# A change to a kernel

A Trainium2 kernel in raw Bass. Each change is traced through the code before it is run; then its result is given, and at the end why.

## The inputs

From the reference program:

~~~python
D_MODEL = 1024
BATCH = 1
SEQ = 256
DEPTH = 2
PLE_DIM = 256
HEAD_DIM = 128
MIX_WIDTH = D_MODEL
N_HEADS_A = MIX_WIDTH // (2 * HEAD_DIM)
A_QK_DIM = HEAD_DIM // 2
A_V_DIM = HEAD_DIM
N_HEADS_B = MIX_WIDTH // (2 * HEAD_DIM)
N_HEADS_C = MIX_WIDTH // HEAD_DIM
ROPE_THETA = 500000.0
ROPE_FRACTION = 4
QBLK = 128
DILATED_PATTERNS = ((128, 1), (512, 4), (2048, 16))
FORGET_BIAS_INIT = 2.0
RMS_EPS = 1e-6
N_EVEN = (DEPTH + 1) // 2
N_ODD = DEPTH // 2
A_QK_WIDTH = N_HEADS_A * 2 * A_QK_DIM
A_V_WIDTH = N_HEADS_A * A_V_DIM
B_WIDTH = N_HEADS_B * HEAD_DIM
EVEN_IN = 2 * A_QK_WIDTH + A_V_WIDTH + 3 * B_WIDTH + N_HEADS_B + MIX_WIDTH
ODD_IN = 4 * MIX_WIDTH
GRID_W = 64
CTX_LEN = 256
HEAD_DIM_2 = 64
A_HEADS = (D_MODEL // HEAD_DIM_2) // 2
A_KV_HEADS = 2
A_WIDTH = A_HEADS * HEAD_DIM_2
B_HEADS = (D_MODEL // HEAD_DIM_2) // 2
B_WIDTH_2 = B_HEADS * HEAD_DIM_2
DECAY_LORA = 64
ICLR_LORA = 64
GATE_LORA = 128
C_HEADS = D_MODEL // HEAD_DIM_2
C_KV_HEADS = 4
def setup_inputs(seed=0):
    out = dict(first_inputs(seed))
    for name, value in second_inputs(seed + 1).items():
        if name != "x":
            out[name + "_2"] = value
    return out
def setup_inputs(seed=0):
    import zlib
    import numpy as np
    out = dict(_drawn_inputs(seed))
    spreads = {}
    factors = {'norm_g': 4.308,
     'b_forget': 64.0,
     'qn_a': 8.0,
     'kn_a': 8.0,
     'qn_b': 8.0,
     'kn_b': 8.0,
     'lam_q1': 8.0,
     'lam_q2': 2.767,
     'subln_g': 8.0,
     'qn_c': 8.0,
     'kn_c': 8.0,
     'b_mod_2': 11.476,
     'q_gain_2': 64.0,
     'k_gain_2': 64.0,
     'rwkv_w2_2': 5.659,
     'rwkv_a0_2': 3.381,
     'rwkv_a2_2': 2.744,
     'rwkv_k_k_2': 64.0,
     'rwkv_k_a_2': 59.576,
     'rwkv_gn_w_2': 64.0,
     'rwkv_gn_b_2': 64.0,
     'sink_2': 177.449,
     'ctx_2': 5.187,
     'c_ctx_2': 5.608,
     'ffn_in_2': 4.73,
     'ffn_out_2': 4.756,
     'rwkv_r_k_2': 8.0,
     'odd_w_in_2': 8.0,
     'odd_w_out_2': 8.0}
    for name, (base, spread) in spreads.items():
        noise = np.random.default_rng([zlib.crc32(name.encode()), seed]).standard_normal(out[name].shape)
        drawn = base * np.exp(spread * noise) if base else spread * noise
        out[name] = __import__('jax').numpy.asarray(drawn.astype(out[name].dtype))
    for name, factor in factors.items():
        out[name] = (out[name] * factor).astype(out[name].dtype)
    return out
~~~

## The kernel

This version passes the check below. Parts that the changes do not touch are left out, as marked.

~~~python
from contextlib import ExitStack
import numpy as np
import concourse.bass as bass
from concourse import mybir
ALU = mybir.AluOpType
ACT = mybir.ActivationFunctionType
F32 = mybir.dt.float32
F32R = mybir.dt.float32r
I32 = mybir.dt.int32
AX_X = mybir.AxisListType.X
P = 128
D = 1024
KC = D // P
SEQ = 256
CTX = 256
TOK = SEQ + CTX
COLS = 256
TILE = KC * COLS
RING = 3
BANKS = 8
# ... lines 21 to 23 left out
D_FF = 2816
FFC = D_FF // P
C = 64
EPS = 1e-6
# ... lines 28 to 32 left out
LEVELS = 6
# ... lines 34 to 36 left out
    def __init__(self, scores, parts, outs, dst, bufs, mask=None, mask_at=0, sink=None, pad=None, minus=False):
        self.scores, self.parts, self.outs, self.dst, self.bufs = scores, parts, outs, dst, bufs
        self.mask, self.mask_at, self.sink, self.pad, self.minus = mask, mask_at, sink, pad, minus
        self.width = sum(width for _, _, width, _ in scores)
# ... lines 41 to 93 left out
        later, earlier = (b, a) if direction == 0 else (a, b)
# ... lines 95 to 118 left out
    "window": 4 * SEQ, "pad_log": 2, "sel": 4 * SEQ, "wkv_masks": 2 * N_MASKS * C, "eye64": C, "reset": TOK,
}
# ... lines 121 to 127 stand in the diff
def columns(widths):
    at, out = 0, {}
# ... lines 130 to 134 left out
    for layer in range(2):
# ... lines 136 to 175 left out
        self.slot, self.taken = 0, 0
# ... lines 177 to 182 left out
FF_OUT_PARTS = [(0, 8), (8, 8), (16, 6)]
# ... lines 184 to 189 left out
    halves = [("v", tile, m, j) for j, tile in enumerate(mixer["v"]) for m in range(2)]
# ... lines 191 to 203 left out
        for what, later in (("rope", 12), ("stat", 10), ("root", 11), ("square", 9)):
# ... lines 205 to 225 left out
    for at, item in enumerate(main + [("none", 0)]):
        yield item
        for what, later in places:
# ... lines 229 to 238 left out
        self.flat, self.tok, self.gain, self.dim, self.scale, self.rope = flat, tok, gain, dim, scale, rope
# ... lines 240 to 251 left out
        for kind, tile, m, _ in mixer_halves(layer):
# ... lines 253 to 275 left out
        self.kind, self.tile, self.m, self.k0, self.nk, self.c = kind, tile, m, k0, nk, c
def ffn_halves(order, n):
    halves = []
    for at, (name, which, j) in enumerate(order):
# ... lines 280 to 287 left out
    halves = []
    for name, j in BLENDS[layer]:
        at = order.index((name, 0, j))
# ... lines 291 to 300 left out
    at = order.index(("w_out_2e", 0, 0))
# ... lines 302 to 305 left out
    def next(self):
        self.n += 1
        return (self.n - 1) % BANKS, (self.n - 1) // BANKS
# ... lines 309 to 312 left out
        before = self.seen.get(name, 0)
        self.seen[name] = before + more
        return before
def build(nc, ins, out):
    order = weight_order()
    with ExitStack() as ctx:
        def sb(name, shape, dt=F32, stack=ctx):
            return stack.enter_context(nc.sbuf_tensor(name, shape, dt))
        sems = {}
        def sem(name):
            if name not in sems:
                sems[name] = ctx.enter_context(nc.semaphore(name))
            return sems[name]
        psum = [ctx.enter_context(nc.psum_tensor(f"bank{b}", [P, 512], F32)) for b in range(BANKS)]
        bank_full = [sem(f"bank_full{b}") for b in range(BANKS)]
        bank_free = [sem(f"bank_free{b}") for b in range(BANKS)]
        slot_loaded = [sem(f"slot_loaded{r}") for r in range(RING)]
        x = sb("x", [P, KC, TOK])
        with ExitStack() as own:
            hn = sb("hn", [P, KC, TOK], F32, own)
        w_hi = sb("w_hi", [P, SPLITS, KC, P], F32R)
        w_lo = sb("w_lo", [P, SPLITS, KC, P], F32R)
        ring = [sb(f"ring{r}", [P, TILE]) for r in range(RING)]
# ... lines 336 to 341 left out
        c_silu = sb("c_silu", [P, 2, D])
        rstd = sb("rstd", [P, TOK])
# ... lines 344 to 346 left out
        ms2 = sb("ms2", [P, 2, TOK])
# ... lines 348 to 355 left out
        def param(name, k=0, n=1):
            a, _ = par_at[name]
            return par[:, a + k:a + k + n]
# ... lines 359 to 391 left out
        ph5 = phase("ffn", {n: ([P, k, TOK], F32R) for n, k in (("x_hi", KC), ("x_lo", KC), ("h_hi", FFC), ("h_lo", FFC))})
# ... lines 393 to 395 left out
        parts_of = [blend_halves(order, layer) for layer in range(2)]
        parts_out = out_halves(order)
        def split_half(n):
            if n < SPLITS:
                chunks = slice(FFC - 2 * (SPLITS - n), FFC - 2 * (SPLITS - n) + 2)
                return [ph5[name][:, chunks, :].rearrange("p c (k m) -> p (c k) m", m=P) for name in ("h_hi", "h_lo")]
            return w_hi[:, n % SPLITS], w_lo[:, n % SPLITS]
        def last_half(n):
            s = n % LAST_SPLITS
            return [ph5[name][:, 4 * s:4 * s + 4, SEQ:TOK].rearrange("p c (k m) -> p c k m", m=P) for name in ("h_hi", "h_lo")]
        def mixed_half(layer):
            return lambda n: (mixed[layer]["w_hi"][:, n % SPLITS], mixed[layer]["w_lo"][:, n % SPLITS])
# ... lines 408 to 652 left out
        def _(pool):
# ... lines 654 to 661 left out
        def _(pe):
            turns, tally = Turns(), Tally()
            tile_no = [0]
# ... lines 665 to 670 left out
            def take_bank():
                b, use = turns.next()
                if use:
                    pe.wait_ge(bank_free[b], use)
                return psum[b], bank_full[b]
            done_tiles, last_product = [0], [0]
            def take_tile():
                n = tile_no[0]
                tile_no[0] += 1
                if done_tiles[0]:
                    b, use = last_product[0] % BANKS, last_product[0] // BANKS
                    pe.wait_ge(bank_full[b], use + 1)
                    pe.nop().then_inc(sem("tile_used"), done_tiles[0])
                    done_tiles[0] = 0
                pe.wait_ge(slot_loaded[n % RING], 16 * (n // RING + 1))
                return ring[n % RING]
            def release_tile():
                done_tiles[0] += 1
                last_product[0] = turns.n - 1
            def first(mm):
                if done_tiles[0]:
                    mm.then_inc(sem("tile_used"), done_tiles[0])
                    done_tiles[0] = 0
            def start():
# ... lines 695 to 697 left out
            def sum_squares(c, tok):
                if c == 0:
                    sums.append(take_bank())
                    sums_base[0] = tally("squares", KC)
                bank, full = sums[-1]
                pe.wait_ge(sem("squares"), sums_base[0] + c + 1)
                mm = pe.matmul(bank[:, 0:tok], ones, squares[c % 4][:, 0:tok], start=c == 0, stop=c == KC - 1)
                if c < 4:
                    mm.then_inc(sem("square_taken"), 1)
                elif c == KC - 1:
                    mm.then_inc(full, 1)
            sums, sums_base = [], [0]
# ... lines 710 to 719 left out
            def wait_normed(kc):
                pe.wait_ge(sem("normed"), tally.seen.get("normed", 0) - KC + kc + 1)
# ... lines 722 to 724 left out
            def project(name, layer, tok):
                o = ph4["o"] if layer else ph2["o"]
                for c in range(KC):
                    m = c % 2
# ... lines 729 to 735 stand in the diff
                            first(mm)
# ... lines 737 to 747 stand in the diff
                    pe.wait_ge(sem("w_split"), b_w + c + 1)
                    tile_no[0] = h.tile + 1
                    if h.m == 1:
# ... lines 751 to 757 stand in the diff
                        mm = pe.matmul(bank[:, 0:tok], high[:, kc, :], hi, start=kc == 0, stop=False)
                        if kc == 0:
                            first(mm)
                        mm = pe.matmul(bank[:, 0:tok], high[:, kc, :], lo, start=False, stop=False)
                        if kc == 0 and c > 0:
# ... lines 763 to 773 stand in the diff
                steps = blend_steps(layer)
# ... lines 775 to 785 stand in the diff
                    high, low = mixed_half(layer)(n)
                    for kc in range(KC):
                        wait_normed(kc)
                        hi, lo = mixed[layer]["x_hi"][:, kc, :], mixed[layer]["x_lo"][:, kc, :]
# ... lines 790 to 792 left out
                        mm = pe.matmul(bank[:, :], high[:, kc, :], lo, start=False, stop=False)
                        if kc == 0 and n > 0:
                            mm.then_inc(sem("w_used"), 1)
# ... lines 796 to 828 stand in the diff
                        norms(what, i)
                    elif what == "unit":
                        if i < len(units):
                            pe.wait_ge(sem("heads_roped"), b_r + blend_needs(layer, i))
                        if i == 3:
                            b, use = held["v"]
                            pe.wait_ge(bank_free[b], use + 1)
# ... lines 836 to 856 left out
            def attention(us):
                n = len(us)
                b_p, b_t = tally("p_ready", n), tally("pT_ready", n)
                def step(i):
                    if i < n:
                        u = us[i]
                        bank, full = take_bank()
                        at = 0
# ... lines 865 to 941 left out
            def leave(layer):
# ... lines 943 to 972 left out
                for c in range(KC):
# ... lines 974 to 977 left out
                    for kc in range(KC):
                        if c == 0:
                            b, use = added[kc]
                            pe.wait_ge(bank_free[b], use + 1)
# ... lines 982 to 988 left out
                    if c >= 2:
                        sum_squares(c - 2, (SEQ, TOK)[layer])
                for c in (KC - 2, KC - 1):
                    sum_squares(c, (SEQ, TOK)[layer])
# ... lines 993 to 999 stand in the diff
                        release_tile()
                    if h.kind != "out" or h.k0 == 0:
                        if h.kind == "out" and h.m == 1:
                            second = take_bank()
                        else:
                            bank, full = take_bank()
                            if h.kind == "out":
# ... lines 1007 to 1025 stand in the diff
                        mm = pe.matmul(bank[:, 0:tok], w_high, lo, start=False, stop=False)
                        if kc == 0 and n > 0:
                            mm.then_inc(sem("w_used"), 1)
# ... lines 1029 to 1043 stand in the diff
                def rates(w, d, part):
                    rows, cols = by_head(d), (slice(0, TOK), half_cols[1], half_cols[0])[part]
                    for m in range(4):
# ... lines 1047 to 1059 left out
                def read(what, hf, g):
# ... lines 1061 to 1225 left out
        def _(act):
# ... lines 1227 to 1229 left out
            def link(ins):
                chain[0] += 1
                ins.then_inc(sem("act_step"), 1)
                act.wait_ge(sem("act_step"), chain[0])
            def full_bank():
                b, use = turns.next()
                act.wait_ge(bank_full[b], use + 1)
                return psum[b], bank_free[b]
            def wait_read(free):
                act.wait_ge(free, (turns.n - 1) // BANKS + 1)
            def start():
# ... lines 1241 to 1243 left out
                act.wait_ge(sem("params_in"), 16)
                bank, free = full_bank()
                nc.scalar.activation(lam[:, 2:4], bank[:, 0:2], ACT.Exp).then_inc(free, 1)
                other_table()
                act.wait_ge(sem("c_in"), 16)
                nc.scalar.activation(c_silu[:], c_silu[:], ACT.Silu).then_inc(sem("c_silu_ready"), 1)
# ... lines 1250 to 1256 stand in the diff
            def project_parts(tok):
                used = tally("w_used", KC - 1)
                act.dma_start(c_silu[:], ins["c"]).then_inc(sem("c_in"), 16)
                split_high(parts_out, 0, used, mixed_half(0), 0)
                for kc in range(KC):
                    nc.scalar.activation(ph2["x_hi"][:, kc, 0:tok], ph2["o"][:, kc, 0:tok], ACT.Copy).then_inc(sem("o_hi_ready"), 1)
                split_high(parts_out, 1, used, mixed_half(0), 0)
                came = []
                for c in range(KC):
# ... lines 1266 to 1272 stand in the diff
                        act.wait_ge(bank_free[b], use + 1)
                        square(c - 1, tok)
# ... lines 1275 to 1283 stand in the diff
                norms, (scores, _) = head_norms(blend_steps(layer)), attention(units)
                def dense(n):
# ... lines 1286 to 1292 left out
                    if layer:
                        nc.scalar.activation(ph4["q"][:, h.c, :], bank[:, :], ACT.Copy,
                                             scale=1.0 if h.c >= 8 else 0.125).then_inc(free, 1)
# ... lines 1296 to 1298 left out
                def values():
                    for half in range(2 if layer else 1):
                        bank, free = full_bank()
                        v = ph4["v"][:, 2 * half:2 * half + 2, :] if layer else ph2["v"][:, :, :]
                        nc.scalar.activation(v.rearrange("p t c -> p (t c)"), bank[:, :], ACT.Copy).then_inc(free, 1)
# ... lines 1304 to 1332 left out
            def exp_and_ln():
                if table[0] != "natural_log_exp_and_others":
                    table[0] = "natural_log_exp_and_others"
# ... lines 1336 to 1342 stand in the diff
                link(nc.scalar.activation(r, v, ACT.Ln))
                nc.scalar.activation(r, r, ACT.Exp, scale=-0.5).then_inc(sem("root_ready"), 1)
            def square(c, tok):
                if c >= 4:
                    act.wait_ge(sem("square_taken"), taken[0] + c - 3)
# ... lines 1348 to 1350 left out
            taken = [0]
            def split_high(halves, n, used, place=split_half, private=SPLITS):
                h = halves[n]
                act.wait_ge(slot_loaded[h.tile % RING], 16 * (h.tile // RING + 1))
                if n >= SPLITS + private:
                    act.wait_ge(sem("w_used"), used + n - SPLITS + 1)
                nc.scalar.activation(place(n)[0][:, 0:h.nk, :], raw_half(h), ACT.Copy).then_inc(sem("w_hi_ready"), 1)
            def split_high_last(halves, n, used):
                h = halves[n]
                act.wait_ge(slot_loaded[h.tile % RING], 16 * (h.tile // RING + 1))
                if n >= LAST_SPLITS:
                    act.wait_ge(sem("w_used"), used + n - LAST_SPLITS + 1)
                nc.scalar.activation(last_half(n)[0][:, 0:h.nk // 2], raw_last(h), ACT.Copy).then_inc(sem("w_hi_ready"), 1)
            def norm_stage(kind, which, tok, summed):
                exp_and_ln()
                if not summed:
# ... lines 1367 to 1373 stand in the diff
                            split_high_last(halves_of[3], n, 0)
                        else:
# ... lines 1376 to 1382 stand in the diff
                    for kc in range(KC):
                        act.wait_ge(sem("x_scaled"), b + kc + 1)
                        for k in range(tok // SEQ):
                            cols = slice(k * SEQ, (k + 1) * SEQ)
                            last = nc.scalar.activation(hn[:, kc, cols], hn[:, kc, cols], ACT.Identity,
                                                        scale=modv[:, layer, v + 1, kc, k:k + 1],
                                                        bias=modv[:, layer, v, kc, k:k + 1])
                        link(last)
                        x_hi = (ph5 if kind == "split" else mixed[layer])["x_hi"]
                        nc.scalar.activation(x_hi[:, kc, 0:tok], hn[:, kc, 0:tok], ACT.Copy).then_inc(sem("x_hi_ready"), 1)
# ... lines 1393 to 1408 left out
            def attention(us):
# ... lines 1410 to 1412 left out
                def step(i):
# ... lines 1414 to 1421 left out
                    if i < n:
# ... lines 1423 to 1425 left out
                        for k in range(u.parts):
                            last = nc.scalar.activation(u.bufs["p"][:, i % 3, k * w:(k + 1) * w], psum[b][:, k * w:(k + 1) * w], ACT.Exp,
# ... lines 1428 to 1500 left out
            def leave(layer):
# ... lines 1502 to 1508 left out
                def embedded(c):
                    act.wait_ge(sem("x_embedded"), b_x + c + 1)
                    if c >= 4:
                        act.wait_ge(sem("square_taken"), taken[0] + c - 3)
# ... lines 1513 to 1515 left out
                    nc.scalar.activation(squares[c % 4][:, 0:SEQ], hn[:, c, 0:SEQ], ACT.Square).then_inc(sem("squares"), 1)
                    if c == KC - 1:
# ... lines 1518 to 1528 stand in the diff
            def ffn(layer, which, tok):
                halves = halves_of[2 * layer + which]
# ... lines 1531 to 1533 left out
                def updated(h):
                    b, use = pair_of[h.c // 2][h.m]
                    act.wait_ge(bank_free[b], use + 1)
                    square(h.c, tok)
                pair_of = {}
                for n, h in enumerate(halves):
# ... lines 1540 to 1544 left out
                    if h.kind == "gate":
                        bank, free = full_bank()
                        nc.scalar.activation(ffn_gate[:, h.c % 2, 0:tok], bank[:, 0:tok], ACT.Silu).then_inc(sem("gate_ready"), 1)
                        act.wait_ge(sem("gate_ready"), b_g + h.c + 1)
                        act.nop().then_inc(free, 1)
                    elif h.kind == "up":
                        turns.next()
                        act.wait_ge(sem("product_ready"), b_p + h.c + 1)
                        nc.scalar.activation(ph5["h_hi"][:, h.c, 0:tok], ffn_hidden[:, h.c % 2, 0:tok],
                                             ACT.Copy).then_inc(sem("hidden_hi"), 1)
# ... lines 1555 to 1561 stand in the diff
                        updated(before)
                updated(h)
            def load_two():
                act.dma_start(ph2["const"][:], ins["two"]).then_inc(sem("two_in"), 16)
                act.dma_start(ph2["small"][:], ins["small_two"]).then_inc(sem("two_in"), 16)
            def load_window():
                act.dma_start(ph4["const"][:], ins["win"]).then_inc(sem("window_in"), 16)
            def recurrence():
                def rates(w, d, part):
                    other_table()
                    for m in range(4):
                        bank, free = full_bank()
                        if w == "w2" and d == 0:
                            last = nc.scalar.activation(ph3["lw"][:, m, :], bank[:, :], ACT.Sigmoid, bias=param("w0", m))
                        elif w == "w2":
                            for hf in (1, 0):
                                last = nc.scalar.activation(sig1[hf][:, m, :], bank[:, half_cols[hf]], ACT.Sigmoid, bias=param("w0", 4 + m))
                        else:
                            hf = 2 - part
                            last = nc.scalar.activation(rate[d][hf][:, m, :], bank[:, half_cols[hf]], ACT.Sigmoid, bias=param("a0", 4 * d + m))
# ... lines 1582 to 1601 left out
                def read(what, hf, g):
# ... lines 1603 to 1687 left out
        def _(dve):
# ... lines 1689 to 1691 left out
            def link(ins):
                chain[0] += 1
                ins.then_inc(sem("dve_step"), 1)
                dve.wait_ge(sem("dve_step"), chain[0])
            def full_bank():
                b, use = turns.next()
                dve.wait_ge(bank_full[b], use + 1)
                return psum[b], bank_free[b]
# ... lines 1700 to 1707 left out
                        dve.wait_ge(sem("c_silu_ready"), 2 if t else 1)
# ... lines 1709 to 1725 left out
            def start():
# ... lines 1727 to 1729 left out
                dve.wait_ge(bank_free[b], use + 1)
                link(V.tensor_tensor(lam[:, 4:5], lam[:, 3:4], lam[:, 2:3], ALU.subtract))
                link(V.tensor_scalar(lam[:, 5:6], lam[:, 4:5], -LAM_INIT, None, ALU.add))
                for k, (name, by) in enumerate((("qn_a", 64 ** -0.5), ("qn_b", 128 ** -0.5), ("qn_c", 128 ** -0.5),
                                                ("q_gain", 64 ** -0.5), ("subln", 1.0 - LAM_INIT))):
                    link(V.tensor_scalar(gains[:, k:k + 1], param(name), by, None, ALU.mult))
# ... lines 1736 to 1754 stand in the diff
            sums = []
            split_base = [0]
            def split_low(halves, n, place=split_half):
                h = halves[n]
                if n == 0:
                    split_base[0] = tally("w_hi_ready", len(halves))
                dve.wait_ge(sem("w_hi_ready"), split_base[0] + n + 1)
                high, low = place(n)
                V.tensor_tensor(low[:, 0:h.nk, :], raw_half(h), high[:, 0:h.nk, :].bitcast(F32),
                                ALU.subtract).then_inc(sem("w_split"), 1)
            def split_low_last(halves, n):
# ... lines 1766 to 1769 left out
                high, low = last_half(n)
                V.tensor_tensor(low[:, 0:h.nk // 2], raw_last(h), high[:, 0:h.nk // 2].bitcast(F32),
                                ALU.subtract).then_inc(sem("w_split"), 1)
            def norm(kind, which, tok, summed=None):
# ... lines 1774 to 1787 stand in the diff
                    to = ph5 if kind == "split" else mixed[which[0]]
                    V.tensor_tensor(to["x_lo"][:, kc, 0:tok], hn[:, kc, 0:tok], to["x_hi"][:, kc, 0:tok].bitcast(F32),
                                    ALU.subtract).then_inc(sem("normed"), 1)
# ... lines 1791 to 1806 stand in the diff
                b3 = bank[:, :].rearrange("p (s t) -> p s t", s=2)
                d3 = rec_chunks[c].rearrange("p (s t) -> p s t", s=2)
# ... lines 1809 to 1811 left out
                V.scalar_tensor_tensor(d3[:, :, 0:SEQ - 1], b3[:, :, 1:SEQ], param("mu", 15 + c),
                                       d3[:, :, 0:SEQ - 1], ALU.mult, ALU.add).then_inc(free, 1)
# ... lines 1814 to 1824 left out
                    V.tensor_tensor(ph2["x_lo"][:, kc, 0:tok], ph2["o"][:, kc, 0:tok], ph2["x_hi"][:, kc, 0:tok].bitcast(F32),
                                    ALU.subtract).then_inc(sem("o_split"), 1)
# ... lines 1827 to 1834 left out
            def blend(layer):
# ... lines 1836 to 1838 left out
                for what, i in blend_order(layer):
# ... lines 1840 to 1846 left out
                    elif what == "values":
                        for half in range(2 if layer else 1):
                            turns.next()
# ... lines 1850 to 1855 stand in the diff
                parts = [(0, slice(0, SEQ)), (1, slice(SEQ, TOK))][:tok // SEQ]
                for k, cols in parts:
                    last = V.scalar_tensor_tensor(x[:, c, cols], bank[:, cols], modv[:, layer, v, c, k:k + 1],
                                                  x[:, c, cols], ALU.mult, ALU.add)
                last.then_inc(free, 1)
# ... lines 1861 to 2028 left out
            def ffn(layer, which, tok):
# ... lines 2030 to 2035 left out
                for n, h in enumerate(halves):
# ... lines 2037 to 2050 left out
                    elif h.kind == "up":
# ... lines 2052 to 2056 left out
                        dve.nop().then_inc(free, 1)
                    else:
# ... lines 2059 to 2062 left out
                        if h.k0 + h.nk == FFC:
                            b, use = pair[h.m]
# ... lines 2065 to 2076 stand in the diff
                def sums(d, hf, n):
                    cols = half_cols[hf]
                    inc, exc, sig = (ph3["rt"][:, :, cols], ph3["kt"][:, :, cols], ph3["lw"][:, :, cols]) if d == 0 else (inc1, exc1, sig1[hf])
# ... lines 2080 to 2082 left out
                    elif d == 0:
                        link(V.tensor_tensor(exc, inc, sig, ALU.subtract))
                        dve.nop().then_inc(sem("logs"), 1)
# ... lines 2086 to 2113 left out
                def bonus_in(hf):
                    cols = half_cols[hf]
                    for m in range(4):
                        last = V.scalar_tensor_tensor(bonus_of[hf][:, m, :], ph3["r"][:, m, cols], param("r_k", m), ph3["k"][:, m, cols],
# ... lines 2118 to 2249 left out
def _cols(v):
    return np.asarray(v).reshape(-1, P).T
# ... lines 2252 to 2258 left out
def _by_head(order, width=64):
    return np.concatenate([np.arange(h * width, (h + 1) * width) for h in order])
def _lay_out(i):
# ... lines 2262 to 2276 left out
    for n, (name, a, j) in enumerate(order):
# ... lines 2278 to 2283 left out
        elif name == "ffn_out":
            k0, nk = FF_OUT_PARTS[j[0]]
# ... lines 2286 to 2294 left out
    params = {
# ... lines 2296 to 2300 left out
        "b_mod": _cols(f["b_mod_2"].reshape(-1)), "mu": _cols(f["rwkv_mu_2"][0].reshape(-1)),
        "w0": _cols(f["rwkv_w0_2"][0].reshape(-1)), "a0": _cols(f["rwkv_a0_2"][0].reshape(-1)),
# ... lines 2303 to 2309 stand in the diff
    small_one += [_feature_major(f["p"][k, 0]).reshape(P, -1) for k in range(2)]
    small_two = [f["rwkv_w2_2"][0].reshape(P, -1), f["rwkv_a2_2"][0].reshape(P, -1), f["rwkv_g2_2"][0]]
# ... lines 2312 to 2334 left out
~~~

## The check

Each version is built for the chip and then run in the instruction-level simulator with its race detector on. The run must end, and the outputs must be finite and agree with the reference within bounds. A version can fail by a data race, a semaphore race, a deadlock, NaN or inf, wrong values, a read of memory that it has not written, or a refusal by the build. The simulator fills memory that was never written with NaN and refuses most reads of bytes that still belong to an earlier tile.

## Change 1, to the kernel above

~~~diff
--- before.py
+++ after.py
@@ -121,7 +121,7 @@
 PARAMS = {
     "norm_g": 16, "qn_a": 1, "kn_a": 1, "qn_b": 1, "kn_b": 1, "qn_c": 1, "kn_c": 1, "subln": 1,
     "lam": 4, "b_forget": 1, "b_mod": 144, "mu": 30, "w0": 8, "a0": 8, "k_k": 4, "k_a": 4,
-    "r_k": 4, "gn_w": 4, "gn_b": 4, "q_gain": 1, "k_gain": 1, "sink": 16, "final": 8,
+    "r_k": 4, "gn_w": 4, "gn_b": 4, "q_gain": 1, "k_gain": 1, "sink": 16, "final": 8, "eps": 1,
 }
 SMALL_ONE = {"w_f": KC * 4, "p0": 2 * SEQ, "p1": 2 * SEQ}
 SMALL_TWO = {"w2": 512, "a2": 512, "g2": 512}
@@ -729,7 +729,12 @@
                     if m == 0:
                         w = take_tile()
                     bank, full = take_bank()
+                    if m == 1 and c > 1:
+                        sum_squares(c - 3, tok)
+                        sum_squares(c - 2, tok)
                     for kc in range(KC):
+                        if c == KC - 1 and kc == KC - 2:
+                            sum_squares(KC - 2, tok)
                         mm = pe.matmul(bank[:, 0:tok], w[:, kc * COLS + m * P:kc * COLS + (m + 1) * P],
                                        o[:, kc, 0:tok], start=kc == 0, stop=kc == KC - 1)
                         if kc == 0:
@@ -737,11 +742,7 @@
                     mm.then_inc(full, 1)
                     if m == 1:
                         release_tile()
-                        if c > 1:
-                            sum_squares(c - 3, tok)
-                            sum_squares(c - 2, tok)
-                for c in (KC - 2, KC - 1):
-                    sum_squares(c, tok)
+                sum_squares(KC - 1, tok)
             def project_parts(tok):
                 b_w, b_o = tally("w_split", KC), tally("o_split", KC)
                 for c, h in enumerate(parts_out):
@@ -751,7 +752,12 @@
                         release_tile()
                     bank, full = take_bank()
                     high, low = mixed_half(0)(c)
+                    if h.m == 1 and c > 1:
+                        sum_squares(c - 3, tok)
+                        sum_squares(c - 2, tok)
                     for kc in range(KC):
+                        if c == KC - 1 and kc == KC - 2:
+                            sum_squares(KC - 2, tok)
                         if c == 0:
                             pe.wait_ge(sem("o_split"), b_o + kc + 1)
                         hi, lo = ph2["x_hi"][:, kc, 0:tok], ph2["x_lo"][:, kc, 0:tok]
@@ -763,11 +769,7 @@
                             mm.then_inc(sem("w_used"), 1)
                         mm = pe.matmul(bank[:, 0:tok], low[:, kc, :], hi, start=False, stop=kc == KC - 1)
                     mm.then_inc(full, 1)
-                    if h.m == 1 and c > 1:
-                        sum_squares(c - 3, tok)
-                        sum_squares(c - 2, tok)
-                for c in (KC - 2, KC - 1):
-                    sum_squares(c, tok)
+                sum_squares(KC - 1, tok)
             def blend(layer):
                 halves, units = parts_of[layer], blend_units(layer)
                 b_w = tally("w_split", len(halves))
@@ -775,11 +777,33 @@
                 norms, scores = head_norms(steps), attention(units)
                 b_r = tally("heads_roped", sum(st.rope is not None for st in steps))
                 held = {}
+                def k_and_values():
+                    pe.wait_ge(sem("w_split"), b_w + 1)
+                    tile_no[0] = halves[0].tile + 1
+                    w = ring[halves[0].tile % RING]
+                    high, low = mixed_half(layer)(0)
+                    (bank, full), (v_bank, v_full) = take_bank(), take_bank()
+                    held["v"] = (turns.n - 1) % BANKS, (turns.n - 1) // BANKS
+                    for kc in range(KC):
+                        wait_normed(kc)
+                        hi, lo = mixed[layer]["x_hi"][:, kc, :], mixed[layer]["x_lo"][:, kc, :]
+                        mm = pe.matmul(bank[:, :], high[:, kc, :], hi, start=kc == 0, stop=False)
+                        if kc == 0:
+                            first(mm)
+                        pe.matmul(bank[:, :], high[:, kc, :], lo, start=False, stop=False)
+                        mm = pe.matmul(bank[:, :], low[:, kc, :], hi, start=False, stop=kc == KC - 1)
+                        if kc == KC - 1:
+                            mm.then_inc(full, 1)
+                        for t in range(4):
+                            mm = pe.matmul(v_bank[:, t * P:(t + 1) * P], hn[:, kc, t * P:(t + 1) * P], w[:, kc * COLS + P:(kc + 1) * COLS],
+                                           start=kc == 0 and t == 0, stop=kc == KC - 1, skip_group_check=True)
+                    mm.then_inc(v_full, 1)
+                    release_tile()
                 def dense(n):
                     h = halves[n]
                     pe.wait_ge(sem("w_split"), b_w + n + 1)
                     tile_no[0] = h.tile + 1
-                    if h.kind != "k" and (h is halves[-1] or halves[n + 1].tile != h.tile):
+                    if (h is halves[-1] or halves[n + 1].tile != h.tile):
                         release_tile()
                     bank, full = take_bank()
                     held[h.kind, h.c] = (turns.n - 1) % BANKS, (turns.n - 1) // BANKS
@@ -796,33 +820,32 @@
                         mm = pe.matmul(bank[:, :], low[:, kc, :], hi, start=False, stop=kc == KC - 1)
                     mm.then_inc(full, 1)
                 def values():
-                    if layer:
-                        w, c0, width = take_tile(), 0, COLS
-                    else:
-                        at = halves[0].tile
-                        pe.wait_ge(slot_loaded[at % RING], 16 * (at // RING + 1))
-                        w, c0, width = ring[at % RING], P, P
-                    per_bank = 512 // width
-                    for t in range(4):
-                        if t % per_bank == 0:
-                            bank, full = take_bank()
-                            held["v"] = (turns.n - 1) % BANKS, (turns.n - 1) // BANKS
-                        to = bank[:, t % per_bank * width:(t % per_bank + 1) * width]
-                        for kc in range(KC):
-                            wait_normed(kc)
-                            mm = pe.matmul(to, hn[:, kc, t * P:(t + 1) * P],
-                                           w[:, kc * COLS + c0:kc * COLS + c0 + width], start=kc == 0, stop=kc == KC - 1)
+                    w = take_tile()
+                    taken = [take_bank() for _ in range(2)]
+                    held["v"] = (turns.n - 1) % BANKS, (turns.n - 1) // BANKS
+                    for kc in range(KC):
+                        wait_normed(kc)
+                        for t in range(4):
+                            bank, full = taken[t // 2]
+                            mm = pe.matmul(bank[:, t % 2 * COLS:(t % 2 + 1) * COLS], hn[:, kc, t * P:(t + 1) * P],
+                                           w[:, kc * COLS:(kc + 1) * COLS], start=kc == 0 and t % 2 == 0, stop=kc == KC - 1,
+                                           skip_group_check=True)
                             if t == 0 and kc == 0:
                                 first(mm)
-                        if t % per_bank == per_bank - 1:
-                            mm.then_inc(full, 1)
+                            if t % 2 and kc == KC - 1:
+                                mm.then_inc(full, 1)
                     release_tile()
                 for what, i in blend_order(layer):
-                    if what == "half":
+                    if (what, i, layer) == ("half", 0, 0):
+                        k_and_values()
+                    elif what == "half":
                         dense(i)
                     elif what == "values":
-                        values()
+                        if layer:
+                            values()
                     elif what in ("stat", "rope"):
+                        if (what, i) == ("rope", 0):
+                            pe.wait_ge(sem("window_in" if layer else "two_in"), 16 if layer else 32)
                         if layer:
                             b, use = held["q", (8, 9, 0, 1, 2, 3, 4, 5, 6, 7)[i]]
                             pe.wait_ge(bank_free[b], use + 1)
@@ -993,7 +1016,32 @@
             def ffn(layer, which, tok):
                 halves = halves_of[2 * layer + which]
                 b_h, b_w = tally("hidden", FFC), tally("w_split", len(halves))
+                last_ffn = layer == 1 and which == 1
+                def parts(n, kc):
+                    return (t[:, kc // 2, kc % 2, :] if last_ffn else t[:, kc, :] for t in (last_half(n) if last_ffn else split_half(n)))
+                taken = [take_bank(), take_bank()]
+                for kc in range(KC):
+                    wait_normed(kc)
+                    hi, lo = ph5["x_hi"][:, kc, 0:tok], ph5["x_lo"][:, kc, 0:tok]
+                    for n, (bank, full) in enumerate(taken):
+                        if kc == 0:
+                            pe.wait_ge(sem("w_split"), b_w + n + 1)
+                            tile_no[0] = halves[n].tile + 1
+                            if n:
+                                release_tile()
+                        w_high, w_low = parts(n, kc)
+                        mm = pe.matmul(bank[:, 0:tok], w_high, hi, start=kc == 0, stop=False)
+                        if kc == 0:
+                            first(mm)
+                        mm = pe.matmul(bank[:, 0:tok], w_high, lo, start=False, stop=False)
+                        if n and kc == KC - 1:
+                            mm.then_inc(sem("w_used"), 1)
+                        mm = pe.matmul(bank[:, 0:tok], w_low, hi, start=False, stop=kc == KC - 1)
+                        if kc == KC - 1:
+                            mm.then_inc(full, 1)
                 for n, h in enumerate(halves):
+                    if n < 2:
+                        continue
                     pe.wait_ge(sem("w_split"), b_w + n + 1)
                     tile_no[0] = h.tile + 1
                     if h.m == 1:
@@ -1007,19 +1055,21 @@
                                 lead = bank, full
                     if h.kind == "out":
                         bank, full = second if h.m else lead
-                    last_ffn = layer == 1 and which == 1
-                    high, low = last_half(n) if last_ffn else split_half(n)
+                    summing = h.kind == "out" and h.k0 + h.nk == FFC and h.m == 1 and h.c > 1
+                    if summing:
+                        sum_squares(h.c - 3, tok)
+                        sum_squares(h.c - 2, tok)
                     for kc in range(h.nk):
                         k = h.k0 + kc
-                        w_high, w_low = (t[:, kc // 2, kc % 2, :] if last_ffn else t[:, kc, :] for t in (high, low))
+                        if summing and h.c == KC - 1 and kc == h.nk - 2:
+                            sum_squares(KC - 2, tok)
+                        w_high, w_low = parts(n, kc)
                         if h.kind == "out":
                             hi, lo, last = ph5["h_hi"][:, k, 0:tok], ph5["h_lo"][:, k, 0:tok], k == FFC - 1
                             if h.c == 0:
                                 pe.wait_ge(sem("hidden"), b_h + k + 1)
                         else:
                             hi, lo, last = ph5["x_hi"][:, kc, 0:tok], ph5["x_lo"][:, kc, 0:tok], kc == KC - 1
-                            if n == 0:
-                                wait_normed(kc)
                         mm = pe.matmul(bank[:, 0:tok], w_high, hi, start=k == 0, stop=False)
                         if kc == 0:
                             first(mm)
@@ -1029,15 +1079,11 @@
                         mm = pe.matmul(bank[:, 0:tok], w_low, hi, start=False, stop=last)
                     if last:
                         mm.then_inc(full, 1)
-                    if h.kind == "out" and last and h.m == 1 and h.c > 1:
-                        for c in (h.c - 3, h.c - 2):
-                            sum_squares(c, tok)
-                for c in (KC - 2, KC - 1):
-                    sum_squares(c, tok)
+                sum_squares(KC - 1, tok)
             def load_two():
-                pe.wait_ge(sem("two_in"), 32)
+                pass
             def load_window():
-                pe.wait_ge(sem("window_in"), 16)
+                pass
             def recurrence():
                 def two(t):
                     return t.rearrange("p (k t) -> p k t", k=2)
@@ -1250,7 +1296,9 @@
             def project(name, layer, tok):
                 for c in range(KC):
                     if c == 4:
-                        turns.next()
+                        sums.append(turns.next())
+                    if c == KC - 2:
+                        exp_and_ln()
                     b, use = turns.next()
                     act.wait_ge(bank_free[b], use + 1)
                     square(c, tok)
@@ -1266,7 +1314,12 @@
                     if 2 <= c + 1 < KC:
                         split_high(parts_out, c + 1, used, mixed_half(0), 0)
                     if c == 4:
-                        turns.next()
+                        sums.append(turns.next())
+                    if c == 5:
+                        other_table()
+                        act.wait_ge(sem("c_in"), 32)
+                        nc.scalar.activation(c_silu[:], c_silu[:], ACT.Silu).then_inc(sem("c_silu_ready"), 1)
+                        exp_and_ln()
                     came.append(turns.next())
                     if c:
                         b, use = came[c - 1]
@@ -1275,9 +1328,6 @@
                 b, use = came[KC - 1]
                 act.wait_ge(bank_free[b], use + 1)
                 square(KC - 1, tok)
-                other_table()
-                act.wait_ge(sem("c_in"), 32)
-                nc.scalar.activation(c_silu[:], c_silu[:], ACT.Silu).then_inc(sem("c_silu_ready"), 1)
             def blend(layer):
                 halves, units = parts_of[layer], blend_units(layer)
                 used = tally("w_used", len(halves) - 1)
@@ -1336,7 +1386,12 @@
                     act.preload_act_table_set(table[0])
             def other_table():
                 table[0] = None
-            roots = [0]
+            roots, sums = [0], []
+            def root_of_sums(r, tok):
+                b, use = sums[-1]
+                act.wait_ge(bank_full[b], use + 1)
+                link(nc.scalar.activation(r, psum[b][:, 0:tok], ACT.Ln, scale=1.0 / D, bias=param("eps")))
+                nc.scalar.activation(r, r, ACT.Exp, scale=-0.5).then_inc(sem("root_ready"), 1)
             def root(r, v):
                 roots[0] += 1
                 act.wait_ge(sem("mean_ready"), roots[0])
@@ -1367,7 +1422,8 @@
                     for kc in range(KC):
                         act.wait_ge(sem(f"x_in{kc // 2}"), 16)
                         nc.scalar.activation(hn[:, kc, 0:tok], x[:, kc, 0:tok], ACT.Square).then_inc(sem("squares"), 1)
-                    turns.next()
+                    sums.append(turns.next())
+                root_of_sums(rstd[:, 0:tok], tok)
                 if kind == "split":
                     for n in range(SPLITS):
                         if which == (1, 6):
@@ -1376,7 +1432,6 @@
                             split_high(halves_of[2 * which[0] + (which[1] > 0)], n, 0)
                 if kind == "mixed":
                     split_high(parts_of[which[0]], 0, 0, mixed_half(which[0]), 0)
-                root(rstd[:, 0:tok], ms2[:, 0, 0:tok])
                 if kind in ("split", "mixed"):
                     layer, v = which
                     b = tally("x_scaled", KC)
@@ -1518,11 +1573,13 @@
                         taken[0] += 4
                 for c in range(KC):
                     if c == 3:
-                        turns.next()
+                        sums.append(turns.next())
                     bank, free = full_bank()
                     if c >= 2:
                         act.wait_ge(sem("gate_used"), b_u + c - 1)
                     nc.scalar.activation(ph1["gate"][:, c % 2, :], bank[:, 0:SEQ], ACT.Sigmoid).then_inc(free, 1)
+                    if c == KC - 1:
+                        exp_and_ln()
                     if c:
                         embedded(c - 1)
                 embedded(KC - 1)
@@ -1555,7 +1612,9 @@
                     else:
                         if h.k0 == 0 and h.m == 0:
                             if h.c == 4:
-                                turns.next()
+                                sums.append(turns.next())
+                            if h.c == KC - 2:
+                                exp_and_ln()
                             pair_of[h.c // 2] = [turns.next(), turns.next()]
                     before = halves[n - 1]
                     if n and before.kind == "out" and before.k0 + before.nk == FFC:
@@ -1736,19 +1795,20 @@
             GAIN = {"qn_a": gains[:, 0:1], "qn_b": gains[:, 1:2], "qn_c": gains[:, 2:3], "q_gain": gains[:, 3:4],
                     "subln": gains[:, 4:5], "kn_a": param("kn_a"), "kn_b": param("kn_b"), "kn_c": param("kn_c"), "k_gain": param("k_gain"), "unit": ones[:, 0:1]}
             roots = [0]
-            def mean(v, tok, scale, eps_value, taken=None):
-                if taken is None:
-                    bank, free = full_bank()
-                else:
-                    b, use = taken
-                    dve.wait_ge(bank_full[b], use + 1)
-                    bank, free = psum[b], bank_free[b]
+            def mean(v, tok, scale, eps_value):
+                bank, free = full_bank()
                 link(V.tensor_scalar(v, bank[:, 0:tok], scale, eps_value, ALU.mult, ALU.add))
                 dve.nop().then_inc(free, 1)
                 dve.nop().then_inc(sem("mean_ready"), 1)
-            def refine(r, v):
+            def mean_of_sums(v, tok):
+                b, use = sums[-1]
+                dve.wait_ge(bank_full[b], use + 1)
+                link(V.tensor_scalar(v, psum[b][:, 0:tok], 1.0 / D, EPS, ALU.mult, ALU.add))
+            def refine(r, v, read=None):
                 roots[0] += 1
                 dve.wait_ge(sem("root_ready"), roots[0])
+                if read is not None:
+                    dve.nop().then_inc(read, 1)
                 link(V.tensor_tensor(v, v, r, ALU.mult))
                 link(V.scalar_tensor_tensor(v, v, -0.5, r, ALU.mult, ALU.mult))
                 link(V.scalar_tensor_tensor(r, v, 1.5, r, ALU.add, ALU.mult))
@@ -1774,14 +1834,12 @@
                 summed = kind != "gain" if summed is None else summed
                 if not summed:
                     dve.wait_ge(sem("params_in"), 16)
-                mean(ms2[:, 0, 0:tok], tok, 1.0 / D, EPS, sums[-1] if summed else None)
+                    sums.append(turns.next())
+                mean_of_sums(ms2[:, 0, 0:tok], tok)
+                refine(rstd[:, 0:tok], ms2[:, 0, 0:tok], bank_free[sums[-1][0]])
                 if kind == "split":
                     halves = halves_of[2 * which[0] + (which[1] > 0)]
                     split = split_low_last if which == (1, 6) else split_low
-                    split(halves, 0)
-                if kind == "mixed":
-                    split_low(parts_of[which[0]], 0, mixed_half(which[0]))
-                refine(rstd[:, 0:tok], ms2[:, 0, 0:tok])
                 b_hi = tally("x_hi_ready", KC) if kind in ("split", "mixed") else 0
                 def low_part(kc):
                     dve.wait_ge(sem("x_hi_ready"), b_hi + kc + 1)
@@ -1791,16 +1849,19 @@
                 for kc in range(KC):
                     if kind in ("split", "mixed"):
                         V.tensor_tensor(hn[:, kc, 0:tok], x[:, kc, 0:tok], rstd[:, 0:tok], ALU.mult).then_inc(sem("x_scaled"), 1)
-                        if kind == "split" and kc == 1:
+                        if kc == 0 and kind == "mixed":
+                            split_low(parts_of[which[0]], 0, mixed_half(which[0]))
+                        elif kc == 0:
+                            split(halves, 0)
+                        elif kc == 2 and kind == "split":
                             split(halves, 1)
-                        if kc >= 2:
-                            low_part(kc - 2)
+                        if kc:
+                            low_part(kc - 1)
                     else:
                         g = param("norm_g", 8 * which + kc) if kind == "gain" else param("final", kc)
                         V.scalar_tensor_tensor(hn[:, kc, 0:tok], x[:, kc, 0:tok], g, rstd[:, 0:tok],
                                                ALU.mult, ALU.mult).then_inc(sem("normed"), 1)
                 if kind in ("split", "mixed"):
-                    low_part(KC - 2)
                     low_part(KC - 1)
             def shift(c):
                 bank, free = full_bank()
@@ -1850,6 +1911,8 @@
                     elif what == "unit":
                         scores(i, before != "unit")
                     elif what != "none":
+                        if (what, i) == ("rope", 0):
+                            dve.wait_ge(sem("window_in" if layer else "two_in"), 16 if layer else 32)
                         norms(what, i)
                     before = what
             def gated_add(bank, free, layer, v, c, tok):
@@ -2065,12 +2128,11 @@
                             dve.wait_ge(bank_full[b], use + 1)
                             gated_add(psum[b], bank_free[b], layer, 2 if which == 0 else 8, h.c, tok)
             def load_two():
-                dve.wait_ge(sem("two_in"), 32)
                 link(V.tensor_tensor(keep[:], param("mu", 0, 15), param("mu", 15, 15), ALU.add))
                 link(V.tensor_scalar(keep[:], keep[:], -1.0, 1.0, ALU.mult, ALU.add))
                 link(V.tensor_scalar(less[:], param("k_a", 0, 4), -1.0, 1.0, ALU.mult, ALU.add))
             def load_window():
-                dve.wait_ge(sem("window_in"), 16)
+                pass
             def recurrence():
                 def two(t):
                     return t.rearrange("p (k t) -> p k t", k=2)
@@ -2303,7 +2365,7 @@
         "k_k": _cols(f["rwkv_k_k_2"][0]), "k_a": _cols(f["rwkv_k_a_2"][0]), "r_k": _cols(f["rwkv_r_k_2"][0].reshape(-1)),
         "gn_w": _cols(f["rwkv_gn_w_2"][0]), "gn_b": _cols(f["rwkv_gn_b_2"][0]),
         "q_gain": twice(f["q_gain_2"][0]), "k_gain": twice(f["k_gain_2"][0]),
-        "sink": np.broadcast_to(f["sink_2"][0][None], (P, 16)), "final": _cols(f["final_gain_2"]),
+        "sink": np.broadcast_to(f["sink_2"][0][None], (P, 16)), "final": _cols(f["final_gain_2"]), "eps": np.full((P, 1), EPS, np.float32),
     }
     assert all(params[n].shape[1] == w for n, w in PARAMS.items())
     small_one = [we[:, 3072:3076].reshape(KC, P, 4).transpose(1, 0, 2).reshape(P, -1)]
~~~

### Trace

1. Hunks in order.
- PARAMS gains `"eps": 1`; the last hunk packs `np.full((P, 1), EPS)` under that name.
- `project`, `project_parts` (PE): `sum_squares` moves ahead of each odd half's products. The sum for chunk 6 falls at kc 6 of chunk 7.
- `blend` (PE): `k_and_values` fuses half 0 and layer 0's values. `values` runs kc outermost with one `start` per bank. The `two_in`/`window_in` waits move to `("rope", 0)`.
- `ffn` (PE): halves 0 and 1 interleave over kc. `load_two` and `load_window` become `pass`.
- ACT: `turns.next()` for the sums bank is recorded in `sums`, tables preload earlier, the second SiLU moves to c == 5, and `root_of_sums` reads PSUM.
- DVE: `mean_of_sums`, `refine(..., read)`, splits moved into the kc loop, phase waits moved.

2. `eps`. The assert compares `params[n].shape[1]` with 1, and the packed array is `[P, 1]`. The operand `bias=param("eps")` is an SBUF `[P,1]` fp32 column, legal on ScalarE. Is it loaded before its first read? `start` on ACT holds `act.wait_ge(sem("params_in"), 16)`. The order of `start` and the first `norm_stage` is in left-out lines. DVE's own `params_in` wait in `norm` hints that the norm could come first there, but settles nothing for ACT. This stays open.

3. Turn order in `project`. At c=3, m=1, `take_bank()` for chunk 3 runs, then `sum_squares(0)` takes the sums bank, then chunk 4 takes the next. Before, the sums bank also followed chunk 3's bank. ACT still calls `turns.next()` at c == 4, ahead of chunk 4's. `project_parts` agrees. In `ffn` the pair (2,3) already holds both banks when c=3 sums, and ACT takes the sums turn at h.c == 4. Sequences match.

4. Can the earlier sums deadlock? At c=3 PE waits for squares 0 and 1, which need banks 0 and 1 added. Those products were issued earlier. Square 4 waits `square_taken` 1, given by sum 0 at c=3. Square 6 needs 3, given by sum 2 at c=5, and square 7 needs 4, given by sum 3 there. At c=7, kc=6 the wait is for square 6, whose product is complete before chunk 7's products start. In `ffn`, ACT reaches `updated` for c=6 at the half of c=7. That half's split was needed before PE got there. No cycle appears, and `sum_squares(KC - 1, tok)` closes the bank.

5. `ffn` prelude. At kc=0 PE waits `normed` once, then `w_split` b_w+1 and b_w+2. DVE issues split 0 at kc 0, `low_part(0)` at kc 1 and split 1 at kc 2, none of which needs PE. `w_used` is raised once, at n=1, kc=7. Half 0's low product for kc=7 is issued before it, and TensorE matmuls complete in program order, so "half 0 done" holds. n=2 gives the second increment. The count stays `len(halves) - 1`.

6. `k_and_values`. The raw tile `w` is read without its own `slot_loaded` wait. `split_high` waits for that slot, then `w_hi_ready`, then `w_split`, then PE's `b_w + 1`, so the load is ordered. `hn` and the split operands are under `wait_normed(kc)`. `release_tile()` follows the last product, and its increment rides on a later `first(mm)`.

7. PSUM bits in the value bank. Columns 0–127 get `start` at kc=0, t=0. The Trainium skill's PSUM page says this clears the bits of the whole 2 KiB bank, so t=1..3 at kc=0 overwrite and later kc add. The k product sits in another bank. In `values`, t=0 and t=2 start their separate banks. Sound.

8. Does taking the value bank right after k match ACT and DVE? They take it at the "values" item. The old `dense` withheld the release for `"k"` and `values` released it, which suggests adjacency. `blend_order` itself is left out, so that is inference. `held["k", 0]` is no longer set; the printed lookups use `"q"` and `"v"` only.

9. Norm counters. `mean_ready` now rises only in `mean`, and ACT's `roots` only in `root`, so they pair. Each root gives one `root_ready`, counted by `refine`. For `rstd`, ACT now overwrites it without a mean wait. The norms' earlier readers are ordered by `x_scaled`, or for the gain norm through `normed`, the products, `bank_free` of the adds and the squares. `bank_free` of the sums bank is raised after DVE's linked read and after `root_ready`, which follows ACT's linked Ln. The release is sound.

10. Same bank, two readers. ACT waits `bank_full` and reads `psum[b]` in Ln; DVE waits the same `bank_full` and reads it in `tensor_scalar`. Nothing orders the two reads. The PSUM page counts ScalarE-read with VectorE-read on one bank and quadrant as a collision on silicon. No value depends on their order, and both only read, so a memory-race test has no write to pair. Whether the detector models read-read collisions is not shown. This is the largest visible risk.

11. Moved loads. `two_in` and `window_in` are waited at `("rope", 0)` by PE and DVE. Does `stat` read the phase constants first? Its operands are left out. Units wait on `heads_roped`, so they come later. DVE's remaining `load_two` work reads only `mu` and `k_a` parameters. Old wait values 32 and 16 are retained.

12. Tables. The SiLU at c == 5 waits `c_in` 32, whose DMA is issued at the top of `project_parts`, and `exp_and_ln()` follows it. In `leave` the preload follows the last Sigmoid; in `ffn` it follows all gates. Later squares and copies are in every set, as the activation page says of cheap functions.

13. Weighing. No printed line yields wrong values, a cycle or an uninitialised read. Remaining exposures are the concurrent bank read, the unseen order of ACT's `start`, and constants possibly used by `stat`. The riskiest new access is ACT's Ln from the shared sums bank; `dve.nop().then_inc(read, 1)` after `root_ready` protects its reuse, though it does not separate the two reads. A pass is forecast with moderate confidence, a bank conflict or data race being the leading alternative.

Verdict before the run: it passes the check (chance of passing: 62 in 100).

### Result

The version failed with a data race.

~~~text
PsumBankConflict: PSUM bank conflict (core 0): Activation READ(bank0) and the earlier DVE READ(bank0) both use PSUM bank 0, partitions 0-31, and nothing orders them: the earlier instruction is DVE instruction #1 and engine Activation is only synchronized with DVE instructions through #0.
Prior Instruction I-20010 : DVE TensorScalarPtr wait:S[bank_full0]>=1 out=[dt.float32@ms2_set:[[1024, 128], [1, 256]]] in=[dt.float32@bank0_set:[[512, 128], [1, 256]], 0.0009765625, 0.000001] op0=AluOpType.mult reverse0=False op1=AluOpType.add reverse1=False apply_transpose=False is_tensor_scalar_addr=False is_scalar_tensor_tensor=False is_tensor_tensor_scan=False negate_second_output=False  update:S[dve_step]++1
Current Instruction I-16226 : ACT Activation wait:S[bank_full0]>=1 out=[dt.float32@rstd_set:[[512, 128], [1, 256]]] in=[dt.float32@bank0_set:[[512, 128], [1, 256]], dt.float32@par_set+264:[[265, 128], [1, 1]], 0.0009765625, 0] func=ActivationFunctionType.Ln  update:S[act_step]++1
~~~

## Trying a fix

Step 10 found it: DVE #1 reads `bank0` in `mean_of_sums`, I-16226 in `root_of_sums`, both behind only `bank_full0` >= 1. DVE must follow ACT's `Ln`; `root_ready` shows that. Step 2's gap is real: first-turn bank0 precedes ACT `start`'s bank, so `eps` needs `params_in`.

~~~diff
--- before.py
+++ after.py
@@ -1424,4 +1424,5 @@
                         nc.scalar.activation(hn[:, kc, 0:tok], x[:, kc, 0:tok], ACT.Square).then_inc(sem("squares"), 1)
                     sums.append(turns.next())
+                act.wait_ge(sem("params_in"), 16)
                 root_of_sums(rstd[:, 0:tok], tok)
                 if kind == "split":
@@ -1804,4 +1805,5 @@
                 b, use = sums[-1]
                 dve.wait_ge(bank_full[b], use + 1)
+                dve.wait_ge(sem("root_ready"), roots[0] + 1)
                 link(V.tensor_scalar(v, psum[b][:, 0:tok], 1.0 / D, EPS, ALU.mult, ALU.add))
             def refine(r, v, read=None):
~~~

`root_ready` rises on `Exp`, after the linked `Ln`, so the DVE read follows ACT's. The count `roots[0] + 1` is the one `refine` awaits next. ACT's root needs nothing from that DVE read, so no cycle arises. The `params_in` load was already awaited by DVE before the old first root. Remaining risk: constants used before `("rope", 0)`, or an ordering that `mean_ready` formerly supplied in left-out lines. Chance of passing: 74 in 100.

The patched version deadlocked.

~~~text
DeadlockException: Deadlock detected!
simulate(): machine quiescent with 9 timeline(s) still parked — deadlock:
  Core 0: PE waits for an instruction of its own.
  Core 0: PE is stuck at I-14398 (EventSemaphore, just before kernel.py:738): bank_full0 (Sem100) is 107 and must be >= 108. PE I-14450 (Matmult, kernel.py:704) would add 1, but comes 43 instructions after this wait, on the same engine; 7 more instructions would add to it.
  Core 0: SP is stuck at I-415 (DMACopy, kernel.py:651): tile_used (Sem127) is 174 and must be >= 175. PE I-14398 (EventSemaphore, just before kernel.py:738) would add 1, but PE is stuck at it; 36 more instructions would add to it.
[cut]
~~~

### A second try, on top of the first

The run got past the `bank0` conflict of the first norm, so the first fault is gone; a second fault of change 1, which it hid, now shows. By line count, 738 is the product in `project`, and PE's I-14398 is `take_tile`'s nop, which raises `tile_used` after `bank_full0` >= 108. The missing increment is I-14450's, line 704, the matmul in `sum_squares`. At c=3 the moved `sum_squares(0, tok)` takes the sums bank after the product bank; `release_tile()` then sets `last_product` to `turns.n - 1`, the sums bank. That bank fills only at chunk 7, but chunk 4's `take_tile` awaits it. The repair must remember the product's turn. `project_parts` and `ffn` release before taking the sums bank and hand over through `first(mm)`, so they need no mend.

~~~diff
--- before.py
+++ after.py
@@ -730,4 +730,5 @@
                         w = take_tile()
                     bank, full = take_bank()
+                    product = turns.n - 1
                     if m == 1 and c > 1:
                         sum_squares(c - 3, tok)
@@ -743,4 +744,5 @@
                     if m == 1:
                         release_tile()
+                        last_product[0] = product
                 sum_squares(KC - 1, tok)
             def project_parts(tok):
~~~

At c=3 `last_product` now names chunk 3's own bank, whose `full` is raised by the product just issued, so `take_tile` can pass and raise `tile_used`. At c=1, 5 and 7 the value is unchanged, and no turn or count shifts. The message is cut, yet the named waits lead back to this one. The remaining risk lies in what runs after this point: the rest of `project`, later `ffn` work and the closing norm. Chance of passing: 84 in 100.

The patched version passed the check.

The pass confirms that both reported faults are gone; the patched version was not run on a chip. The bank is cured, with more order than needed: `root_ready` rises on `Exp`, so DVE's read also waits for `Exp`, though the two reads need only an order, and `Ln` before DVE's read gives one. `product` restores the right turn. That the gap of `eps` "is real" rests partly on left-out lines; no run tested the `params_in` wait alone.

## Why change 1 failed

The deciding rule is on the Trainium skill's PSUM page: no two engines in one bank and quadrant at once, reads against reads included. Before the change only DVE read the sums bank; ACT's `root` waited for `mean_ready` and took `ms2` as its input.

A chip could give wrong results, since one increment releases both reads and they can overlap: the same page reports ScalarE-read with VectorE-read raising `PSUM_COLLISION`, with colliding readers mostly getting wrong data.

The second fault has its own rule: an engine runs its waits in program order, so it cannot pass a wait whose missing increment it issues later itself. Before the change `release_tile()` ran ahead of the sums in `project`, so `turns.n - 1` was still the product's turn.

The trace in hindsight. Step 10 found the pair, cited the right rule and called it the largest visible risk, but discounted it: "both only read, so a memory-race test has no write to pair". It left open whether the detector models such a pair. Its "No value depends on their order" holds only while the two reads do not overlap; on the page's account of colliding readers, step 13's "No printed line yields wrong values" is false for a chip. Two waits on one `bank_full` and nothing else settled it; step 13's pass did not follow.

Step 4's "No cycle appears", which step 13 repeats, is also false for `project`, as the deadlock showed. Step 3 counted the turns but did not follow `last_product`, and the patched version passed once that variable kept the product's turn.

To carry over. When a change lets a second engine read or write a bank and quadrant of PSUM, look for a wait that orders the two accesses; a shared `bank_full` wait orders each only after the matmul. When a bank is taken earlier, recheck every line that uses `turns.n - 1`.
